# A change to a kernel

A Trainium2 kernel in raw Bass. Each change is traced through the code before it is run; then its result is given, and at the end why.

## The inputs

From the reference program:

~~~python
D_MODEL = 2048
BATCH = 1
SEQ = 256
DEPTH = 1
EPS = 1e-6
ROPE_THETA = 10000.0
Q_BLOCK = 128
MLA_HEADS = 8
MLA_Q_RANK = 768
MLA_KV_RANK = 512
MLA_NOPE = 128
MLA_ROPE = 64
MLA_V = 128
MLA_QK = MLA_NOPE + MLA_ROPE
DIFF_HEADS = 8
DIFF_HD = 64
DIFF_VD = 2 * DIFF_HD
PEER_HEADS = 8
PEER_NKEYS = 128
PEER_EXPERTS = PEER_NKEYS * PEER_NKEYS
PEER_QDIM = 256
PEER_HALF = PEER_QDIM // 2
PEER_TOPK = 16
PEER_CHUNK = 128
OFF_CQ = 0
OFF_CKV = OFF_CQ + MLA_Q_RANK
OFF_KR = OFF_CKV + MLA_KV_RANK
OFF_DQ = OFF_KR + MLA_ROPE
OFF_DK = OFF_DQ + DIFF_HEADS * 2 * DIFF_HD
OFF_DV = OFF_DK + DIFF_HEADS * 2 * DIFF_HD
OFF_GATE = OFF_DV + DIFF_HEADS * DIFF_VD
IN_COLS = OFF_GATE + 2 * D_MODEL
DEPTH_2 = 2
RET_HEADS = 4
RET_HEAD_DIM = D_MODEL // 2 // RET_HEADS
RET_WIDTH = RET_HEADS * RET_HEAD_DIM
CONV_WIDTH = D_MODEL - RET_WIDTH
CONV_K = 3
RET_CHUNK = 128
EVEN_IN = 4 * RET_WIDTH + 4 * CONV_WIDTH
ATTN_HEAD_DIM = 64
ATTN_Q_HEADS = D_MODEL // ATTN_HEAD_DIM
WINDOW = 128
def setup_inputs(seed=0):
    out = dict(first_inputs(seed))
    for name, value in second_inputs(seed + 1).items():
        if name != "x":
            out[name + "_2"] = value
    return out
def setup_inputs(seed=0):
    import zlib
    import numpy as np
    out = dict(_drawn_inputs(seed))
    spreads = {}
    factors = {'b_gate': 4.206,
     'g_cq': 5.305,
     'g_ckv': 3.95,
     'od_norm_w_2': 8.0,
     'od_q_norm_w_2': 8.0,
     'od_k_norm_w_2': 8.0,
     'od_sinks_2': 56.242}
    for name, (base, spread) in spreads.items():
        noise = np.random.default_rng([zlib.crc32(name.encode()), seed]).standard_normal(out[name].shape)
        drawn = base * np.exp(spread * noise) if base else spread * noise
        out[name] = __import__('jax').numpy.asarray(drawn.astype(out[name].dtype))
    for name, factor in factors.items():
        out[name] = (out[name] * factor).astype(out[name].dtype)
    return out
~~~

## The kernel

This version passes the check below. Parts that the changes do not touch are left out, as marked.

~~~python
from contextlib import ExitStack
import concourse.bass as bass
from concourse import mybir
import numpy as np
P = 128
T = 256
D = 2048
F32, F32R, U32 = mybir.dt.float32, mybir.dt.float32r, mybir.dt.uint32
ALU, ACT, AX = mybir.AluOpType, mybir.ActivationFunctionType, mybir.AxisListType
EPS = 1e-6
RAW_SLOTS = 4
SPLIT_SLOTS = 2
# ... lines 13 to 15 left out
H = 8
NOPE, ROPE, VD = 128, 64, 128
# ... lines 18 to 33 left out
GEMMS = {"w_narrow": (1, 8), "w_att": (8, 8), "w_gate": (8, 8), "w_uq": (3, 3), "w_ukv": (4, 2), "w_oa": (4, 4),
# ... lines 35 to 40 left out
def route_slot(g, step):
    if g == 0:
        return 17 + step
    return 51 + ROUTE_NEXT * (g - 1) + step * (ROUTE_NEXT - 2) // ROUTE_PAIR
# ... lines 45 to 50 left out
QP_BANKS = [(0, 1, 6, 7), (2, 3, 4, 5)]
# ... lines 52 to 58 left out
for _name, _ in STREAM:
# ... lines 60 to 67 left out
def build(nc, a, out, x2_dram, gates_dram):
    with ExitStack() as ctx:
        def sb(name, cols, dt=F32):
            return ctx.enter_context(nc.sbuf_tensor(name, [P, cols], dt))
        def sem(name):
            return ctx.enter_context(nc.semaphore(name))
# ... lines 74 to 87 left out
        ident = sb("ident", P)
# ... lines 89 to 99 left out
        sums = sb("sums", 16)
        rsum = sb("rsum", 16)
        lam = sb("lam", 4)
# ... lines 103 to 121 left out
        DD = at(26.5, 2, 3072)
# ... lines 123 to 126 left out
        O_D = DD[:, :, 0:1024]
        SQ_D = at(94.5, 2, 1024)
        O1 = at(115.5, 2, 1024)
# ... lines 130 to 139 left out
        S_D = [at(82.5 + 1.625 * k, 386) for k in range(3)]
        PT_D = [at(87.5 + 1.5 * k, 384) for k in range(2)]
# ... lines 142 to 147 left out
        REP = at(17, 2, P)
        QPT = at(50.5, 16, T)
# ... lines 150 to 204 left out
        O3 = at(98, 2, D)
        JUNK3 = at(52, 2, W)
        bank = [ctx.enter_context(nc.psum_tensor(f"bank{b}", [P, 512], F32)) for b in range(8)]
# ... lines 208 to 218 left out
        turned = sem("turned")
# ... lines 220 to 225 left out
        norm_root = sem("norm_root")
        tm_ready = sem("tm_ready")
        region_free = sem("region_free")
        act_in = sem("act_in")
        act_out = sem("act_out")
        x2_saved = sem("x2_saved")
# ... lines 232 to 237 stand in the diff
        rstd_taken = sem("rstd_taken")
        low_out = sem("low_out")
        score_out = sem("score_out")
        zero_ready = sem("zero_ready")
        gates_zeroed = sem("gates_zeroed")
        routed = sem("routed")
# ... lines 244 to 267 left out
        def _(sp):
# ... lines 269 to 291 left out
            def load_x(q, part=0, parts=1):
                n = W // parts
                s = slice(q * W + part * n, q * W + part * n + n)
                sp.dma_start(X[:, :, s], a["x"].rearrange("(t p) d -> p t d", p=P)[:, :, s])\
                  .then_inc(x_in[4 if part else q], 16)
            def store(c):
                s = slice(c * W, c * W + W)
# ... lines 299 to 331 left out
        def _(gp):
# ... lines 333 to 339 left out
            load(ident[:, :], a["ident"], 0)
# ... lines 341 to 364 left out
            for h in range(H):
# ... lines 366 to 368 left out
                for t in range(2):
                    for k in range(TOPK):
                        c = t * P + h * TOPK + k
                        gp.indirect_dma_start(cells, bass.IndirectOffsetOnAxis(ap=place[:, c:c + 1], axis=0),
                                              picked[:, c:c + 1], None, compute_op=ALU.add).then_inc(scattered, 16)
            gp.wait_ge(scattered, 16 * 2 * TOPK * H)
# ... lines 375 to 394 left out
            row("k_norm", KN, 9)
            row("sinks", SINKS, 9)
            load(COS3, a["cos64"], 9)
            load(SIN3, a["sin64"], 9)
            load(BAND, a["band"], 9)
        SIDE_N = {0: 16, 1: 96, 2: 48, 3: 16, 4: 32, 5: 16, 6: 64, 7: 16, 9: 96, 10: 64}
# ... lines 401 to 419 stand in the diff
               dict(units=[diff_unit(u) for u in range(2 * H)], scale=DIFF_SCALE, mask=CAUSAL, S=S_D, PT=PT_D,
                    score_banks=(4,), turn_banks=(5,), value_banks=(6, 7)),
               dict(units=[swa_unit(h) for h in range(AH)], scale=None, mask=BAND, S=S_3, PT=PT_3,
                    score_banks=(4,), turn_banks=(5,), value_banks=(6,))]
        def values_at(A, u):
            return bank[A["value_banks"][u % len(A["value_banks"])]][:, 0:2 * A["units"][u]["vd"]]
        def seg(S, qb, sink):
            o, n = (0, 128) if qb == 0 else (129, 256)
            return S[:, o:o + n + (1 if sink else 0)]
        def cols(v, k):
            return [v[:, t, k * 128:k * 128 + 128] for t in range(2)]
        TURNS = {
# ... lines 432 to 437 left out
            "oa": [cols(O1, k) for k in range(8)],
            "ob": [cols(O_D, k) for k in range(8)],
# ... lines 440 to 449 left out
            "o3": [cols(O3, k) for k in range(16)],
# ... lines 451 to 455 left out
        def _(pe):
            turns = Count()
            ready = Count()
            def turn_pair(pair):
# ... lines 460 to 463 left out
                for k, tile in enumerate(pair):
                    for t in range(2):
                        mm = pe.transpose(dst[:, k * T + t * P:k * T + t * P + P], tile[t], ident[:, :])
                mm.then_inc(turned, 1)
            def gemm_chunk(name, c, i, body, width=W, beside=None, slot=0, first_wait=None, feed=None):
                _, nb = GEMMS[name]
# ... lines 470 to 474 left out
                for q in range(nb):
# ... lines 476 to 481 left out
                    for kk in range(2):
                        there = 2 * b + kk + 1 if i is None else i * (2 * body * nb) + (2 * b + kk + 1)
                        k = 2 * home(name, q) + kk
                        s = slice(kk * width, kk * width + width)
                        first, last = q == 0 and kk == 0, q == nb - 1 and kk == 1
# ... lines 487 to 490 left out
                        for t in range(2):
                            pe.matmul(acc[t], xh[t], h_[:, s], start=first, stop=False)
                            pe.matmul(acc[t], xl[t], h_[:, s], start=False, stop=False)
                        pe.wait_ge(lo_ready, there)
                        for t in range(2):
                            mm = pe.matmul(acc[t], xh[t], l_[:, s], start=False, stop=last)
                        if width == W:
                            mm.then_inc(block_used, 1)
                    if width < W:
                        mm.then_inc(block_used, 2)
                    if beside is not None:
                        beside(slot + q)
            def feeder(name, wait):
                todo = list(enumerate(pairs(name)))
# ... lines 505 to 532 left out
            def attention_steps(k):
                A, s = ATT[k], att[k]
                U = A["units"]
                def scores(u):
                    nb = len(A["score_banks"])
                    if u >= nb:
                        pe.wait_ge(s["masked"], u - nb + 1)
                    dst = bank[A["score_banks"][u % nb]]
                    qk = U[u]["qk"]
                    for o, q0, k0, n in ((0, 0, 0, 128), (128, 128, 0, 256)):
                        for j, (q, kk) in enumerate(qk):
                            mm = pe.matmul(dst[:, o:o + n], q[:, q0:q0 + 128], kk[:, k0:k0 + n], start=j == 0,
                                           stop=j == len(qk) - 1)
                    mm.then_inc(s["scores"], 1)
                def turn_probs(u):
                    pe.wait_ge(s["exp"], u + 1)
                    nb = len(A["turn_banks"])
                    if u >= nb:
                        pe.wait_ge(s["taken"], u - nb + 1)
                    dst = bank[A["turn_banks"][u % nb]]
                    S = A["S"][u % 3]
                    for j, o in enumerate((0, 129, 257)):
                        mm = pe.transpose(dst[:, j * P:j * P + P], S[:, o:o + 128], ident[:, :])
                    mm.then_inc(s["turned"], 1)
                def values(u):
                    pe.wait_ge(s["taken"], u + 1)
                    nb = len(A["value_banks"])
                    if u >= nb:
                        pe.wait_ge(s["out"], u - nb + 1)
                    pt, dst, vd, v = A["PT"][u % 2], values_at(A, u), U[u]["vd"], U[u]["v"]
                    pe.matmul(dst[:, 0:vd], pt[:, 0:128], v[0], start=True, stop=True)
                    pe.matmul(dst[:, vd:2 * vd], pt[:, 128:256], v[0], start=True, stop=False)
                    pe.matmul(dst[:, vd:2 * vd], pt[:, 256:384], v[1], start=False, stop=True).then_inc(s["pv"], 1)
                return scores, turn_probs, values
            def attention(k):
                scores, turn_probs, values = attention_steps(k)
                n = len(ATT[k]["units"])
                for step in range(n + 3):
                    if step == 2:
                        pe.wait_ge(chunk_out, FIRST_CHUNK["w_oa"])
                    if step < n:
                        scores(step)
                    if 2 <= step < n + 2:
                        turn_probs(step - 2)
                    if step >= 3:
                        values(step - 3)
                    if step in (5, 7, 9):
                        turn_oa(step // 2 - 2)
            def turn_oa(j):
                pe.wait_ge(att[0]["out"], 2 * j + 2)
# ... lines 583 to 585 left out
            pe.transpose(bank[6][:, 0:16], gain_rows[64:80, :], ident[64:80, 64:80]).then_inc(gains_turned, 1)
            def x_there(j):
                if j == 1:
                    pe.wait_ge(x_in[4], 16)
                elif j % 2 == 0:
                    pe.wait_ge(x_in[j // 2], 16)
            gemm_chunk("w_narrow", 0, None, 0, width=320, first_wait=turned_from(turns.n), feed=feeder("h1", x_there))
# ... lines 593 to 599 stand in the diff
                if 16 <= slot < 24:
# ... lines 601 to 616 stand in the diff
            first_lat = turns.n - 4
            turn_pair(pairs("lat")[4])
            def beside_ukv(slot):
                if slot == 5:
                    pe.wait_ge(tm_ready, ready.next())
                if slot >= 5:
                    turn_pair(pairs("ob")[slot - 5])
# ... lines 624 to 655 left out
            def qp_scores(c):
# ... lines 657 to 659 left out
                for t in range(2):
                    for j in range(4):
                        mm = pe.matmul(bank[QP_BANKS[c % 2][t]][:, j * P:j * P + P], QPT[:, 4 * c + j, t * P:t * P + P],
                                       KEYS[:, j % 2], start=True, stop=True)
                    mm.then_inc(score_mm, 1)
            def beside_qp(slot):
                if slot in (13, 21, 29, 37):
                    qp_scores(slot // 8 - 1)
                if slot == 13:
                    pe.wait_ge(tm_ready, ready.next())
                    for t in range(2):
                        mm = pe.transpose(bank[7][:, t * P:t * P + P], REP[:, t], ident[:, :])
                    mm.then_inc(rstd_turned, 1)
            first_h2 = turns.n - 6
            feed = late_feeder("h2", x2_there)
            def high_by_tokens(acc, h_, s, k, first):
                pe.matmul(acc[:, :], h_[:, s], xt[:, qp_tile(k)].rearrange("p w t -> p (w t)"), start=first, stop=False)
            def low_by_tokens(acc, l_, s, k, last):
                return pe.matmul(acc[:, 0:T], l_[:, s], xt_hi[:, qp_tile(k)], start=False, stop=last)
            for c in range(4):
                for q in range(8):
# ... lines 681 to 694 left out
                    for kk in range(2):
                        parts = [slice(kk * W + n * P, kk * W + n * P + P) for n in range(4)]
# ... lines 697 to 700 left out
                        for n in range(4):
                            mm = low_by_tokens(bank[QP_BANKS[c % 2][n]], l_, parts[n], 2 * q + kk, q == 7 and kk == 1)
                        mm.then_inc(block_used, 1)
                    beside_qp(8 * c + q)
            def expert_u(j, i):
# ... lines 706 to 710 left out
                for q in range(2):
                    b = FIRST["w_u"] + 2 * j + q
                    h_, l_ = hi[b % 2], lo[b % 2]
                    for half in range(2):
# ... lines 715 to 717 left out
                        for kk in tiles:
                            high_by_tokens(bank[6 + g % 2], h_, slice(kk * P, kk * P + P), 8 * q + kk, 8 * q + kk == 0)
                        pe.wait_ge(lo_ready, there if i is None else i * 8 + there)
                        for kk in tiles:
                            mm = low_by_tokens(bank[6 + g % 2], l_, slice(kk * P, kk * P + P), 8 * q + kk,
                                               8 * q + kk == 15)
                        mm.then_inc(block_used, 1)
# ... lines 725 to 731 left out
            def expert_v(j, i, first, last):
                for q in range(2):
# ... lines 734 to 739 left out
                    for n in range(2):
                        there = 2 * b + n + 1 if i is None else i * 8 + (2 * b + n + 1)
                        acc = [bank[4 * t + 2 * q + n][:, :] for t in range(2)]
                        s = slice(n * W, n * W + W)
                        pe.wait_ge(hi_ready, there)
                        if first and q == 1 and n == 0:
                            pe.wait_ge(added, N_EXPERT_TILES)
                        for t in range(2):
                            pe.matmul(acc[t], wh[t], h_[:, s], start=first, stop=False)
                            pe.matmul(acc[t], wl[t], h_[:, s], start=False, stop=False)
                        pe.wait_ge(lo_ready, there)
                        for t in range(2):
                            mm = pe.matmul(acc[t], wh[t], l_[:, s], start=False, stop=last)
                        mm.then_inc(block_used, 1)
# ... lines 754 to 764 left out
            def ret_scores(h):
# ... lines 766 to 769 left out
                for o, k0, q0, n in ((0, 0, 0, 256), (256, 128, 128, 128)):
                    for j in range(2):
                        mm = pe.matmul(bank[4 + h % 2][:, o:o + n], T2[:, 8 + 2 * h + j, k0:k0 + 128],
                                       T2[:, 2 * h + j, q0:q0 + n], start=j == 0, stop=j == 1)
                mm.then_inc(ret_mm, 1)
# ... lines 775 to 821 left out
            scores, turn_probs, values = attention_steps(2)
            qk_turns = Count()
            def turn_qk(pair):
# ... lines 825 to 827 left out
                for k, tile in enumerate(pair):
                    for t in range(2):
                        mm = pe.transpose(bank[7][:, k * T + t * P:k * T + t * P + P], tile[t], ident[:, :])
                mm.then_inc(qk_turned, 1)
            def beside_oin(slot):
# ... lines 833 to 836 left out
                g, part = divmod(slot - 16, 8)
# ... lines 838 to 842 left out
                if 0 <= u < AH:
                    if u % 8 == 0:
                        pe.wait_ge(qk_taken, 2 + 2 * (u // 8 + 1))
                    scores(u)
                if 0 <= u - 3 < AH:
                    turn_probs(u - 3)
                if 0 <= u - 5 < AH:
                    values(u - 5)
# ... lines 851 to 861 left out
        def _(act):
# ... lines 863 to 867 left out
            def done(ins):
                ins.then_inc(act_step, 1)
                act.wait_ge(act_step, steps.next())
            def split(b, i=None, per=0, width=BLOCK, parts=2):
# ... lines 872 to 878 left out
                for part in range(parts):
# ... lines 880 to 884 left out
                    c = slice(part * width // parts, (part + 1) * width // parts)
                    act.activation(hi[d][:, c], raw[s][:, c], ACT.Copy).then_inc(hi_ready, 2 // parts)
# ... lines 887 to 909 left out
            def gain_pair(name, g, j):
                n = turns.next()
                act.wait_ge(turned, n)
                for e in range(2):
                    k = 2 * home(name, j) + e
                    ins = act.activation(xt_hi[:, k], bank[4 + n % 2][:, e * T:e * T + T], ACT.Copy,
                                         scale=gain[:, g + 2 * j + e:g + 2 * j + e + 1])
                ins.then_inc(turn_hi, 1)
            def plain_pair(name, j):
                n = turns.next()
                act.wait_ge(turned, n)
                k = 2 * home(name, j)
                act.activation(xt_hi[:, k:k + 2], bank[4 + n % 2][:, :].rearrange("p (k t) -> p k t", t=T), ACT.Copy)\
# ... lines 923 to 948 left out
            def attention_steps(k):
                A, s = ATT[k], att[k]
                U = A["units"]
                def exp(u):
                    act.wait_ge(s["masked"], u + 1)
                    S = A["S"][u % 3]
                    for qb in range(2):
                        v = seg(S, qb, U[u]["sink"] is not None)
                        j = 2 * (u % 8) + qb
                        ins = act.activation(v, v, ACT.Exp, bias=nmax[:, j:j + 1], accum_out=sums[:, j:j + 1])
                    ins.then_inc(s["exp"], 1)
                def take(u):
                    act.wait_ge(s["turned"], u + 1)
                    if u >= 2:
                        act.wait_ge(s["pv"], u - 1)
                    src = bank[A["turn_banks"][u % len(A["turn_banks"])]]
                    act.activation(A["PT"][u % 2], src[:, 0:384], ACT.Copy).then_inc(s["taken"], 1)
                return exp, take
            def attention(k):
                exp, take = attention_steps(k)
                n = len(ATT[k]["units"])
                for step in range(n + 2):
                    if step < n:
                        exp(step)
                    if step >= 2:
                        take(step - 2)
                    if step in (6, 8):
                        plain_pair("w_oa", step // 2 - 3)
# ... lines 977 to 980 left out
            for k, g in enumerate(("g_norm2", "g_even", "g_odd", "g_final")):
# ... lines 982 to 984 left out
            done(act.activation(root[:, 0:1], eps[:, 0:1], ACT.Copy))
            split(0, width=640, parts=1)
            act.wait_ge(gains_ready, 1)
            def head_att(slot):
# ... lines 989 to 993 left out
                    else:
                        act.wait_ge(squared, 1)
                    square(X[:, t], JUNK, ss[:, t:t + 1])
                if slot == 5:
                    act.wait_ge(squared, 2)
                    act.activation(root[:, 0:2], ss[:, 0:2], ACT.Sqrt, bias=eps[:, 0:1], scale=1.0 / D)\
# ... lines 1000 to 1006 stand in the diff
                    act.activation(lam[:, 2:4], lam[:, 0:2], ACT.Exp).then_inc(act_out, 1)
                if slot == 16:
# ... lines 1009 to 1020 stand in the diff
                turns.next()
            gemm("w_gate", tail=8, beside=beside_gate)
            plain_pair("w_ukv", 0)
            plain_pair("w_ukv", 1)
            def beside_uq(slot):
                if slot == 0:
# ... lines 1027 to 1032 left out
                if slot == 8:
                    group_root(ss2[:, 0:16], root[:, 0:16], VD)
# ... lines 1035 to 1058 left out
            def beside_qp(slot):
# ... lines 1060 to 1063 left out
                if slot in (15, 23, 31, 39):
                    c = slot // 8 - 1
                    for t in range(2):
                        act.wait_ge(score_mm, 2 * c + t + 1)
                        act.activation(SCORES[:, 16 * t + 4 * c:16 * t + 4 * c + 4].rearrange("p a b -> p (a b)"),
                                       bank[QP_BANKS[c % 2][t]][:, :], ACT.Copy, scale=rs_h2[:, t:t + 1])\
# ... lines 1070 to 1079 left out
            def take_low(j, i=None):
# ... lines 1081 to 1084 left out
                act.activation(u_low[j % 2], bank[6 + (FIRST_CHUNK["w_u"] + j) % 2][:, T:2 * T], ACT.Copy)\
# ... lines 1086 to 1107 left out
            def high_weights(j, i):
# ... lines 1109 to 1117 left out
                act.activation(w_hi[j % 2][:, :], src, ACT.Copy).then_inc(whi_ready, 1)
# ... lines 1119 to 1137 left out
            def beside_ein(slot):
# ... lines 1139 to 1147 left out
                if 73 <= slot < 77:
# ... lines 1149 to 1151 left out
                    act.activation(xt_hi[:, 2 * j:2 * j + 2], T2[:, 8 + 2 * j:10 + 2 * j], ACT.Copy).then_inc(conv_hi, 1)
                if slot == 79:
                    plain_pair("w_eout", 4)
            def head_ein(slot):
                if 2 <= slot < 10:
                    n, t = divmod(slot - 2, 2)
# ... lines 1158 to 1186 left out
            exp, take = attention_steps(2)
            def beside_oin(slot):
                if 0 <= slot - 27 < AH:
                    take(slot - 27)
                if 0 <= slot - 25 < AH:
                    exp(slot - 25)
# ... lines 1193 to 1202 left out
                g, part = divmod(slot - 16, 8)
# ... lines 1204 to 1224 left out
        def _(dve):
# ... lines 1226 to 1229 left out
            def done(ins):
                ins.then_inc(dve_step, 1)
                dve.wait_ge(dve_step, steps.next())
            def split(b, i=None, per=0, width=BLOCK, parts=2):
# ... lines 1234 to 1236 left out
                for part in range(parts):
                    there = 2 * b + (2 // parts) * (part + 1)
                    dve.wait_ge(hi_ready, there if i is None else i * (2 * per) + there)
                    c = slice(part * width // parts, (part + 1) * width // parts)
# ... lines 1241 to 1243 left out
            def gemm(name, take, head=0, tail=0, beside=None, beside_head=None, feed=None, spread=False):
# ... lines 1245 to 1249 left out
                def chunk(c, i):
# ... lines 1251 to 1266 left out
                    ins = take(c, i, 0, bank[2 * (g % 2)])
                    if spread:
                        owed.append(lambda: take(c, i, 1, bank[2 * (g % 2) + 1]).then_inc(chunk_out, 1))
                        return
                    ins = take(c, i, 1, bank[2 * (g % 2) + 1])
# ... lines 1272 to 1280 left out
            def span(c, i, o=0):
                return slice(o + c * W, o + c * W + W) if i is None else bass.ds(i * (2 * W) + (o + c * W), W)
# ... lines 1283 to 1309 left out
            def sum_squares(n):
                dve.wait_ge(squared, n)
                done(dve.tensor_reduce(ss[:, 0:2], ssq[:, 0:8].rearrange("p (t n) -> p t n", t=2), AX.X, ALU.add))
                dve.sem_inc(norm_in, 1)
            def root_to(dst):
                dve.wait_ge(norm_root, roots.next())
                done(dve.reciprocal(dst, root[:, 0:2]))
            def turn_halves(low, high, cols):
                n = turns.next()
                dve.wait_ge(turned, n)
                dve.tensor_copy(low, bank[4 + n % 2][0:64, 0:cols])
                dve.tensor_copy(high, bank[4 + n % 2][64:128, 0:cols]).then_inc(turn_out, 1)
            def turn_take(name, dst, j):
                k = len(pairs(name)[j])
                n = turns.next()
                dve.wait_ge(turned, n)
# ... lines 1326 to 1330 left out
            def norm(src, dst, gain, ask=True, ask_next=False):
                if ask:
                    dve.sem_inc(norm_in, 2)
                for t in range(2):
                    dve.wait_ge(norm_root, roots.next())
                    done(dve.reciprocal(rstd[:, t:t + 1], root[:, t:t + 1]))
# ... lines 1337 to 1340 left out
            def rope(src, dst, n, d, cos, sin, scratch):
# ... lines 1342 to 1348 left out
                for x in dst:
                    ins = dve.tensor_tensor(x, src, rot, ALU.add)
                done(ins)
            def heads(v, n):
                return v.rearrange("p (n d) -> p n d", n=n)
            def attention_steps(k):
                A, s = ATT[k], att[k]
                U = A["units"]
                def mask(u):
# ... lines 1358 to 1364 stand in the diff
                    scale = U[u]["norm"] or [A["scale"]] * 2
                    dve.scalar_tensor_tensor(out=S[:, 0:128], in0=acc[:, 0:128], scalar=scale[0],
                                             in1=A["mask"][:, 0:128], op0=ALU.mult, op1=ALU.add)
                    done(dve.scalar_tensor_tensor(out=S[:, 129:385], in0=acc[:, 128:384], scalar=scale[1],
                                                  in1=A["mask"][:, 128:384], op0=ALU.mult, op1=ALU.add))
                    for qb in range(2):
                        j = 2 * (u % 8) + qb
                        ins = dve.tensor_reduce(nmax[:, j:j + 1], seg(S, qb, sink is not None), AX.X, ALU.max,
                                                negate=True)
                    ins.then_inc(s["masked"], 1)
                def take(u):
                    dve.wait_ge(s["pv"], u + 1)
# ... lines 1377 to 1391 stand in the diff
                mask, take = attention_steps(k)
                n = len(ATT[k]["units"])
                for step in range(n + 3):
                    if step < n:
                        mask(step)
                    if step >= 3:
                        take(step - 3)
                    if step in (6, 8, 10):
                        plain_pair("w_oa", step // 2 - 3)
                dve.wait_ge(att[k]["out"], n)
            def gate(j):
                n, g = divmod(j, GATE_GROUP)
# ... lines 1404 to 1423 left out
                    for t in range(2):
                        v = CQV[:, t, 512:832]
                        ins = dve.tensor_scalar(v, v, rs_h1[:, t:t + 1], None, ALU.mult)
                    done(ins)
            def take_att(c, i, t, acc):
                dst = DD[:, t, span(c - 2, i)] if c >= 2 else CQV[:, t, 0:512] if c else CQV[:, t, 832:1344]
                return dve.tensor_scalar(dst, acc[:, :], rs_h1[:, t:t + 1], None, ALU.mult)
# ... lines 1431 to 1437 stand in the diff
                    dve.wait_ge(chunk_out, FIRST_CHUNK["w_gate"])
                if slot < 12:
                    t, part = divmod(slot, 6)
                    q = heads(DD[:, t, 0:2048], 32)
                    rot = heads(JUNK, 32)
                    h = slice(16 * (part % 2), 16 * (part % 2) + 16)
# ... lines 1444 to 1451 left out
                    if part in (4, 5):
                        done(dve.tensor_tensor(q[:, h], q[:, h], rot[:, h], ALU.add))
                if slot == 12:
# ... lines 1455 to 1459 left out
                    done(dve.tensor_reduce(lam[:, 0:2], JUNK[:, 0:128].rearrange("p (a d) -> p a d", a=2), AX.X,
                                           ALU.add))
# ... lines 1462 to 1467 left out
                if slot == 15:
                    dve.wait_ge(act_out, gives.next())
                    done(dve.tensor_tensor(lam[:, 0:1], lam[:, 3:4], lam[:, 2:3], ALU.subtract))
                    done(dve.tensor_scalar(lam[:, 0:1], lam[:, 0:1], -LAMBDA_INIT, None, ALU.add))
                if slot == 19:
                    norm(CQV[:, :, 0:QR], CQV[:, :, 0:QR], G_CQ, ask=False, ask_next=True)
                if slot == 24:
                    norm(CQV[:, :, 832:1344], CQV[:, :, 832:1344], G_CKV, ask=False)
                if 17 <= slot < 25:
                    j = slot - 17
                    if j < 4:
                        turn_take("diff", TT_D, j)
# ... lines 1480 to 1491 stand in the diff
                    plain_pair("w_uq", slot - 61)
            def take_gate(c, i, t, acc):
# ... lines 1494 to 1500 stand in the diff
            plain_pair("w_ukv", 0)
            plain_pair("w_ukv", 1)
            def beside_uq(slot):
                if slot < 4:
                    t = slot // 2
                    if slot % 2 == 0:
                        done(dve.tensor_tensor(SQ_D[:, t], O_D[:, t], O_D[:, t], ALU.mult))
                    else:
                        done(dve.tensor_reduce(ss2[:, 8 * t:8 * t + 8], heads(SQ_D[:, t], 8), AX.X, ALU.add))
                if slot == 4:
                    dve.sem_inc(norm_in, 1)
            def beside_ukv(slot):
                if slot == 1:
                    dve.wait_ge(norm_root, roots.next())
                    done(dve.reciprocal(rstd[:, 0:16], root[:, 0:16]))
                if 1 <= slot < 5:
                    t = (slot - 1) // 2
                    o = heads(O_D[:, t], 8)
# ... lines 1519 to 1534 left out
            def beside_ob(slot):
                if slot == 0:
                    for t in range(2):
                        rope(heads(CQV[:, t, 768:832], 1),
                             [KR2[:, t, 64 * w:64 * w + 64].unsqueeze(1) for w in range(2)], 1, 64, COS[:, t],
                             SIN[:, t], O1[:, 0])
                    dve.memset(KR_LOW[64:128, :], 0.0)
                    done(dve.memset(KR_HIGH[0:64, :], 0.0))
                if slot in (1, 2):
                    t = slot - 1
                    q = heads(QM[:, t], 8)[:, :, 128:192]
                    rope(q, [heads(QRO[:, t], 8)], 8, 64, COS[:, t], SIN[:, t], O1[:, 0])
# ... lines 1547 to 1564 left out
            def take_a(c, i, t, acc):
# ... lines 1566 to 1568 left out
                return dve.tensor_tensor(MERGED[:, t, s], g, GATES[:, t, D + c * W:D + c * W + W], ALU.add)
# ... lines 1570 to 1574 left out
            gemm("w_out", lambda c, i, t, acc: dve.tensor_tensor(X2[:, t, span(c, i)], acc[:, :], X2[:, t, span(c, i)],
                                                                  ALU.add),
# ... lines 1577 to 1579 left out
            def beside_qp(slot):
# ... lines 1581 to 1592 left out
                if 0 <= c < 4 and n < 4:
                    if n == 0:
                        dve.wait_ge(block_used, 2 * (FIRST["w_qp"] + 8 * (c + 1)))
                    dve.tensor_reduce(QPT[:, 4 * c + n],
                                      bank[QP_BANKS[c % 2][n]][:, :].rearrange("p (w t) -> p t w", w=2), AX.X, ALU.add).then_inc(qpt_out, 1)
                    if n == 3:
                        dve.sem_inc(chunk_out, 1)
            def top16(lists, v, v2, val, idx):
# ... lines 1601 to 1605 left out
                spots = list(enumerate(lists))
# ... lines 1607 to 1622 left out
            in_cell = lambda v, h: v.rearrange("p (t h k) -> p t h k", t=2, h=H)[:, :, h]
            wide = lambda v: v.unsqueeze(3).to_broadcast([P, 2, 16, 16])
            def route_head(h):
# ... lines 1626 to 1630 left out
                for t in range(2):
                    k = 16 * t + 2 * h
                    ins = dve.tensor_tensor(CAND[:, t].rearrange("p (a b) -> p a b", a=16),
                                            VALS[:, k].unsqueeze(2).to_broadcast([P, 16, 16]),
                                            VALS[:, k + 1].unsqueeze(1).to_broadcast([P, 16, 16]), ALU.add)
# ... lines 1636 to 1654 left out
                for half, pick in enumerate((PICK_A, PICK_B)):
# ... lines 1656 to 1660 left out
                for pick, dst in ((PICK_A, ROW), (PICK_B, COL)):
                    for t in range(2):
                        ins = dve.tensor_reduce(dst[:, t, 16 * h:16 * h + 16], pick[:, t], AX.X, ALU.add)
                done(ins)
                yield
                for t in range(2):
                    c = slice(t * P + 16 * h, t * P + 16 * h + 16)
                    ins = dve.tensor_scalar(place_f[:, c], ROW[:, t, 16 * h:16 * h + 16], float(T), token[:, t:t + 1],
                                            ALU.mult, ALU.add)
                done(ins)
                cell = in_cell(place_f, h)
                done(dve.scalar_tensor_tensor(out=cell, in0=COL[:, :, 16 * h:16 * h + 16], scalar=float(P * T), in1=cell,
                                              op0=ALU.mult, op1=ALU.add))
                dve.tensor_copy(in_cell(place[:, :], h), cell)
                yield
            def give_pair(g):
                dve.wait_ge(act_out, gives.n)
                for h in (2 * g, 2 * g + 1):
                    ins = dve.tensor_reduce(of_head(GS.unsqueeze(2), h), of_head(EXPG, h), AX.X, ALU.add)
                done(ins)
                for h in (2 * g, 2 * g + 1):
                    gs = of_head(GS.unsqueeze(2), h)
                    ins = dve.reciprocal(gs, gs)
# ... lines 1684 to 1688 left out
            def routing():
                done(dve.tensor_tensor(PICK_P, ident[:, :], iota[:, :], ALU.mult))
                done(dve.tensor_reduce(token[:, 0:1], PICK_P, AX.X, ALU.add))
                done(dve.tensor_scalar(token[:, 1:2], token[:, 0:1], float(P), None, ALU.add))
                for g in range(4):
                    step = 0
                    for h in (2 * g, 2 * g + 1):
                        for _ in route_head(h):
                            step += 1
                            yield g, step
                    give_pair(g)
                    step += 1
# ... lines 1701 to 1712 left out
            def add_u(j, i=None):
# ... lines 1714 to 1716 left out
                dve.tensor_tensor(dst, acc[:, 0:T], u_low[j % 2], ALU.add).then_inc(u_sum, 1)
# ... lines 1718 to 1744 left out
            def add_x2(n):
                for t in range(2):
                    s = slice(n * W, n * W + W)
                    dve.tensor_tensor(X3[:, t, s], bank[4 * t + n][:, :], H2[:, t, s], ALU.add).then_inc(x3_in, 1)
# ... lines 1749 to 1768 left out
            def beside_ein(slot):
# ... lines 1770 to 1772 left out
                if slot < 12:
                    t, part = divmod(slot, 6)
# ... lines 1775 to 1788 left out
                    if part == 5:
                        done(dve.tensor_tensor(q[:, :, h:RD], q[:, :, h:RD], sq2[:, :, h:RD], ALU.add))
# ... lines 1791 to 1806 left out
                if slot == 35:
                    done(dve.tensor_reduce(ss2[:, 0:8], sq2, AX.X, ALU.add))
                    dve.sem_inc(norm_in, 1)
                if slot == 37:
                    dve.wait_ge(norm_root, roots.next())
                    done(dve.reciprocal(rstd[:, 0:8], root[:, 0:8]))
                if slot in (37, 39):
                    h = slice(0, 4) if slot == 37 else slice(4, 8)
# ... lines 1815 to 1823 left out
                if 41 <= slot < 45:
                    n = turns.next()
                    j = slot - 41
                    dve.wait_ge(turned, n)
# ... lines 1828 to 1831 left out
                if 46 <= slot < 52:
                    tap, half = divmod(slot - 46, 2)
                    for k in range(4 * half, 4 * half + 4):
# ... lines 1835 to 1838 left out
                        else:
                            ins = dve.scalar_tensor_tensor(out=T2[:, k], in0=z, scalar=w, in1=T2[:, k], op0=ALU.mult,
                                                           op1=ALU.add)
# ... lines 1842 to 1847 left out
                if 71 <= slot < 75:
                    n = turns.next()
                    j = slot - 71
                    dve.wait_ge(turned, n)
# ... lines 1852 to 1868 left out
            def head_ein(slot):
# ... lines 1870 to 1876 left out
                if 10 <= slot < 14:
                    t, half = divmod(slot - 10, 2)
# ... lines 1879 to 1912 left out
            add_x3 = lambda c, i, t, acc: dve.tensor_tensor(X3[:, t, span(c, i)], acc[:, :], X3[:, t, span(c, i)],
                                                            ALU.add)
# ... lines 1915 to 1917 left out
            gemm("w_eout", lambda c, i, t, acc: dve.scalar_tensor_tensor(
                out=X3[:, t, span(c, i)], in0=X3[:, t, span(c, i)], scalar=rs_f[:, t:t + 1], in1=acc[:, :],
                op0=ALU.mult, op1=ALU.add), tail=4, beside=beside_eout,
                feed=feed_even)
            mask, take = attention_steps(2)
# ... lines 1923 to 1939 left out
            def beside_oin(slot):
                if 0 <= slot - 24 < AH:
                    mask(slot - 24)
                if 0 <= slot - 29 < AH:
                    take(slot - 29)
# ... lines 1945 to 1961 left out
                if slot == 9:
                    dve.wait_ge(sq_ready, 2)
                    for t in range(2):
                        ins = dve.tensor_reduce(ss3[:, t, 32:36], heads(SQ3[:, t, 0:256], 4), AX.X, ALU.add)
                    done(ins)
                    dve.sem_inc(norm_in, 1)
                if slot == 11:
                    dve.wait_ge(norm_root, roots.next())
                    done(dve.reciprocal(rs3[:, :, 32:36], rt3[:, :, 32:36]))
# ... lines 1971 to 1974 left out
                if slot in (12, 13):
# ... lines 1976 to 1981 left out
                    for w in range(2):
                        ins = dve.tensor_tensor(k3[:, :, w], k, rot, ALU.add)
# ... lines 1984 to 1988 left out
                g, part = divmod(slot - 16, 8)
                if 0 <= g < AKV:
# ... lines 1991 to 1996 left out
                    if part == 1:
                        dve.wait_ge(sq_ready, 2 * (g + 2))
                        for t in range(2):
                            ins = dve.tensor_reduce(ss3[:, t, 8 * g:8 * g + 8], heads(SQ3[:, t], 8), AX.X, ALU.add)
# ... lines 2001 to 2003 left out
                    if part in (2, 3):
                        t = part - 2
                        done(mul(q[t], COSQ[:, t].unsqueeze(1).to_broadcast([P, 8, 64])))
                        done(dve.tensor_tensor(q[t], q[t], rot[t], ALU.add))
                    if part == 3:
                        ready()
                        dve.wait_ge(norm_root, roots.next())
                        done(dve.reciprocal(rs, rt3[:, :, 8 * g:8 * g + 8]))
# ... lines 2012 to 2014 left out
                if slot in (63, 64, 68):
                    c = {63: 0, 64: 1, 68: 2}[slot]
                    dve.wait_ge(act_out, gives.next())
                    done(mul(O3[:, :, 512 * c:512 * c + 512], P3[:, :, 2560 + 512 * c:3072 + 512 * c]))
# ... lines 2019 to 2064 left out
def prepare(v):
# ... lines 2066 to 2068 left out
    att = np.concatenate([w_in[:, ckv:kr], w_in[:, cq:512], w_in[:, dq:gate]], 1)
# ... lines 2070 to 2105 left out
~~~

## The check

Each version is built for the chip and then run in the instruction-level simulator with its race detector on. The run must end, and the outputs must be finite and agree with the reference within bounds. A version can fail by a data race, a semaphore race, a deadlock, NaN or inf, wrong values, a read of memory that it has not written, or a refusal by the build. The simulator fills memory that was never written with NaN and refuses most reads of bytes that still belong to an earlier tile.

## Change 1, to the kernel above

~~~diff
--- before.py
+++ after.py
@@ -232,6 +232,7 @@
         out_saved = sem("out_saved")
         att = [{n: sem(f"att{k}_{n}") for n in ("scores", "masked", "exp", "turned", "taken", "pv", "out")}
                for k in range(3)]
+        mixed = sem("mixed")
         score_mm = sem("score_mm")
         qpt_out = sem("qpt_out")
         rstd_turned = sem("rstd_turned")
@@ -401,19 +402,19 @@
         def mla_unit(h):
             return dict(qk=[(TT[:, h], TT[:, 12 + h]), (TT[:, 8 + h // 2], KR_HIGH if h % 2 else KR_LOW)],
                         v=[KV[:, t, h * 256 + 128:h * 256 + 256] for t in range(2)],
-                        o=[O1[:, t, h * 128:h * 128 + 128] for t in range(2)], add=False, vd=128, sink=None,
+                        o=[O1[:, t, h * 128:h * 128 + 128] for t in range(2)], vd=128, sink=None,
                         norm=None)
         def diff_unit(u):
             h, w = u // 2, u % 2
             return dict(qk=[(TT_D[:, h], (K_HIGH if w else K_LOW)[:, h])],
                         v=[DD[:, t, 2048 + h * 128:2048 + h * 128 + 128] for t in range(2)],
-                        o=[O_D[:, t, h * 128:h * 128 + 128] for t in range(2)], add=w == 1, vd=128, sink=None,
+                        o=[O_D[:, t, h * 128:h * 128 + 128] for t in range(2)], vd=128, sink=None,
                         norm=None)
         def swa_unit(h):
             g = h // (AH // AKV)
             return dict(qk=[(T3[:, h // 2], KZ3[:, g, h % 2])],
                         v=[P3[:, t, 2304 + g * 64:2304 + g * 64 + 64] for t in range(2)],
-                        o=[O3[:, t, h * 64:h * 64 + 64] for t in range(2)], add=False, vd=64, sink=h,
+                        o=[O3[:, t, h * 64:h * 64 + 64] for t in range(2)], vd=64, sink=h,
                         norm=[RS3[:, 36 * t + h:36 * t + h + 1] for t in range(2)])
         ATT = [dict(units=[mla_unit(h) for h in range(H)], scale=MLA_SCALE, mask=CAUSAL, S=S_1, PT=PT_1,
                     score_banks=(0, 1), turn_banks=(2, 3), value_banks=(6, 7)),
@@ -593,7 +594,22 @@
             pe.wait_ge(side[10], SIDE_N[10])
             pe.transpose(bank[7][:, 0:64], gain_rows[0:64, :], ident[0:64, 0:64]).then_inc(gains_turned, 1)
             gemm("w_att", head=2)
-            scores, turn_probs, values = attention_steps(1)
+            diff_scores, _, _ = attention_steps(1)
+            def turn_mixed(h):
+                pe.wait_ge(mixed, h + 1)
+                if h >= 1:
+                    pe.wait_ge(att[1]["taken"], h)
+                for j, o in enumerate((0, 129, 257)):
+                    mm = pe.transpose(bank[5][:, j * P:j * P + P], S_D[2 * h % 3][:, o:o + 128], ident[:, :])
+                mm.then_inc(att[1]["turned"], 1)
+            def values_of(h):
+                pe.wait_ge(att[1]["taken"], h + 1)
+                if h >= 2:
+                    pe.wait_ge(att[1]["out"], h - 1)
+                pt, dst, v = PT_D[h % 2], values_at(ATT[1], h), ATT[1]["units"][2 * h]["v"]
+                pe.matmul(dst[:, 0:VD], pt[:, 0:128], v[0], start=True, stop=True)
+                pe.matmul(dst[:, VD:2 * VD], pt[:, 128:256], v[0], start=True, stop=False)
+                pe.matmul(dst[:, VD:2 * VD], pt[:, 256:384], v[1], start=False, stop=True).then_inc(att[1]["pv"], 1)
             def beside_gate(slot):
                 if slot == 16:
                     pe.wait_ge(tm_ready, ready.next())
@@ -601,16 +617,19 @@
                     turn_pair(pairs("diff")[slot - 16])
                 if slot == 25:
                     pe.wait_ge(turn_out, turns.n)
-                if slot >= 25:
-                    u, odd = divmod(slot - 25, 2)
-                    if not odd and u < 2 * H:
-                        scores(u)
-                    if odd and 0 <= u - 1 < 2 * H:
-                        turn_probs(u - 1)
-                    if odd and 0 <= u - 2 < 2 * H:
-                        values(u - 2)
+                if slot >= 25 and slot % 2 == 1:
+                    u = (slot - 25) // 2
+                    if u < 2 * H:
+                        diff_scores(u)
+                    h, step = divmod(u - 3, 2)
+                    if 0 <= h < H and step == 0:
+                        turn_mixed(h)
+                    h, step = divmod(u - 4, 2)
+                    if 0 <= h < H and step == 0:
+                        values_of(h)
                 if slot == 60:
                     pe.wait_ge(tm_ready, ready.next())
+                    pe.wait_ge(att[1]["taken"], H)
                 if slot >= 60:
                     turn_pair(pairs("lat")[slot - 60])
             gemm("w_gate", tail=8, beside=beside_gate)
@@ -1000,7 +1019,12 @@
                        .then_inc(norm_root, 1)
             gemm("w_narrow", feed=whole(lambda j: gain_pair("w_narrow", G_H1, j)))
             gemm("w_att", head=2, beside_head=head_att)
-            exp, take = attention_steps(1)
+            diff_exp, _ = attention_steps(1)
+            def take_mixed(h):
+                act.wait_ge(att[1]["turned"], h + 1)
+                if h >= 2:
+                    act.wait_ge(att[1]["pv"], h - 1)
+                act.activation(PT_D[h % 2], bank[5][:, 0:384], ACT.Copy).then_inc(att[1]["taken"], 1)
             def beside_gate(slot):
                 if slot == 14:
                     act.wait_ge(act_in, gives.next())
@@ -1009,12 +1033,12 @@
                     norm(CQV[:, :, 0:QR], QR)
                 if slot == 21:
                     norm(CQV[:, :, 832:1344], KVR)
-                if slot >= 27:
-                    u, odd = divmod(slot - 27, 2)
-                    if not odd and 0 <= u - 1 < 2 * H:
-                        take(u - 1)
-                    if not odd and u < 2 * H:
-                        exp(u)
+                h, step = divmod(slot - 32, 4)
+                if 0 <= h < H and step == 0:
+                    take_mixed(h)
+                u, odd = divmod(slot - 27, 2)
+                if 0 <= u < 2 * H and not odd:
+                    diff_exp(u)
                 if slot >= 61:
                     plain_pair("w_uq", slot - 61)
             for pair in pairs("diff"):
@@ -1358,7 +1382,7 @@
                     S, sink = A["S"][u % 3], U[u]["sink"]
                     dve.wait_ge(s["scores"], u + 1)
                     if u >= 3:
-                        dve.wait_ge(s["turned"], u - 2)
+                        dve.wait_ge(s["turned"], (u - 3) // 2 + 1 if k == 1 else u - 2)
                     acc = bank[A["score_banks"][u % len(A["score_banks"])]]
                     if sink is not None:
                         dve.tensor_copy(S[:, 128:386:257], SINKS[:, sink:sink + 1].to_broadcast([P, 2]))
@@ -1377,15 +1401,9 @@
                     j = 2 * (u % 8)
                     vd, o = U[u]["vd"], U[u]["o"]
                     done(dve.reciprocal(rsum[:, j:j + 2], sums[:, j:j + 2]))
-                    if U[u]["add"]:
-                        done(dve.tensor_scalar(rsum[:, j:j + 2], rsum[:, j:j + 2], lam[:, 0:1], None, ALU.mult))
                     for t in range(2):
                         acc = values_at(A, u)[:, t * vd:(t + 1) * vd]
-                        if U[u]["add"]:
-                            ins = dve.scalar_tensor_tensor(out=o[t], in0=acc, scalar=rsum[:, j + t:j + t + 1], in1=o[t],
-                                                           op0=ALU.mult, op1=ALU.add)
-                        else:
-                            ins = dve.tensor_scalar(o[t], acc, rsum[:, j + t:j + t + 1], None, ALU.mult)
+                        ins = dve.tensor_scalar(o[t], acc, rsum[:, j + t:j + t + 1], None, ALU.mult)
                     ins.then_inc(s["out"], 1)
                 return mask, take
             def attention(k):
@@ -1431,7 +1449,28 @@
             gemm("w_att", take_att, head=2, beside_head=head_att)
             dve.wait_ge(side[2], SIDE_N[2])
             mul = lambda v, w: dve.tensor_tensor(v, v, w, ALU.mult)
-            mask, take = attention_steps(1)
+            diff_mask, _ = attention_steps(1)
+            def mix(h):
+                dve.wait_ge(att[1]["exp"], 2 * h + 2)
+                j = 4 * (h % 4)
+                first, second = S_D[2 * h % 3], S_D[(2 * h + 1) % 3]
+                ratio = rsum[:, j + 2:j + 4]
+                done(dve.reciprocal(ratio, sums[:, j + 2:j + 4]))
+                done(dve.scalar_tensor_tensor(out=ratio, in0=ratio, scalar=lam[:, 0:1], in1=sums[:, j:j + 2],
+                                              op0=ALU.mult, op1=ALU.mult))
+                for qb, cols_ in enumerate((slice(0, 128), slice(129, 385))):
+                    ins = dve.scalar_tensor_tensor(out=first[:, cols_], in0=second[:, cols_],
+                                                   scalar=rsum[:, j + 2 + qb:j + 3 + qb], in1=first[:, cols_],
+                                                   op0=ALU.mult, op1=ALU.add)
+                ins.then_inc(mixed, 1)
+            def take_of(h):
+                dve.wait_ge(att[1]["pv"], h + 1)
+                j = 4 * (h % 4)
+                done(dve.reciprocal(rsum[:, j:j + 2], sums[:, j:j + 2]))
+                for t in range(2):
+                    ins = dve.tensor_scalar(ATT[1]["units"][2 * h]["o"][t], values_at(ATT[1], h)[:, t * VD:(t + 1) * VD],
+                                            rsum[:, j + t:j + t + 1], None, ALU.mult)
+                ins.then_inc(att[1]["out"], 1)
             def beside_gate(slot):
                 if slot == 0:
                     dve.wait_ge(side[1], SIDE_N[1])
@@ -1480,12 +1519,15 @@
                     else:
                         turn_halves(K_LOW[0:64, 2 * j - 8:2 * j - 6].rearrange("p a b -> p (a b)"),
                                     K_HIGH[64:128, 2 * j - 8:2 * j - 6].rearrange("p a b -> p (a b)"), 2 * T)
-                if slot >= 26:
-                    u, odd = divmod(slot - 26, 2)
-                    if not odd and u < 2 * H:
-                        mask(u)
-                    if odd and 0 <= u - 2 < 2 * H:
-                        take(u - 2)
+                u, odd = divmod(slot - 26, 2)
+                if 0 <= u < 2 * H and not odd:
+                    diff_mask(u)
+                h, step = divmod(slot - 31, 4)
+                if 0 <= h < H and step == 0:
+                    mix(h)
+                h, step = divmod(slot - 34, 4)
+                if 0 <= h < H and step == 0:
+                    take_of(h)
                 if slot == 25:
                     ready()
                 if slot >= 61:
@@ -1494,7 +1536,7 @@
                 return dve.scalar_tensor_tensor(out=GATES[:, t, span(c, i)], in0=acc[:, :], scalar=rs_h1[:, t:t + 1],
                                                 in1=B_GATE[:, span(c, i)], op0=ALU.mult, op1=ALU.add)
             gemm("w_gate", take_gate, tail=8, beside=beside_gate)
-            dve.wait_ge(att[1]["out"], 2 * H)
+            dve.wait_ge(att[1]["out"], H)
             dve.wait_ge(chunk_out, FIRST_CHUNK["w_uq"])
             dve.sem_inc(act_in, 1)
             gives.next()
~~~

### Trace

1. Hunks in order.
- A new semaphore `mixed`.
- The `add` key leaves the three unit builders.
- PE: `turn_mixed(h)` and `values_of(h)` replace per-unit turns and values (banks 5, 6, 7, `S_D`, `PT_D`). Slots move, and slot 60 gains `wait_ge(att[1]["taken"], H)`.
- ACT: `take_mixed(h)` at slot 32+4h, `diff_exp(u)` at 27+2u.
- DVE `mask`: the reuse wait becomes `(u - 3) // 2 + 1` for k == 1.
- DVE `take`: the `add` branches go.
- DVE: new `mix(h)` at 31+4h and `take_of(h)` at 34+4h, using `rsum`, `sums`, `lam`; masks stay at 26+2u.
- The final DVE wait becomes `out >= H`.

2. Names. The printed users of `add` were in `take`, and both are removed. `VD`, `H`, `S_D`, `PT_D`, `ATT` and `values_at` are in the enclosing scopes. In the DVE's `beside_gate`, `h` is a slice in slots below 12 and is rebound only afterwards. The printed slices between `slot < 12` and the new lines use `h` only there. Closed.

3. Arithmetic. Before, the output was P1·V/s1 + lam·P2·V/s2. `mix` forms ratio = (1/s2)·lam·s1 and first = P1 + ratio·P2; `take_of` multiplies by 1/s1. The result is algebraically the same. Each row block has its own ratio: `enumerate((slice(0, 128), slice(129, 385)))` pairs qb 0 with `rsum[j+2]` and qb 1 with `rsum[j+3]`. These ranges equal `seg` without a sink, and the turns read 0:128, 129:257 and 257:385. Column 128 is never read. Both units of a head share v and o, so `units[2 * h]` supplies both correctly.

4. Indices of `sums`. `diff_exp(u)` writes j = 2·(u%8)+qb. For h=0: units 0, 1 give 0–1 and 2–3. For h=5: units 10, 11 give 4–5 and 6–7, and `4 * (h % 4)` is 4. For h=7: 12–13 and 14–15. Is a sum overwritten before `take_of(h)` reads it? Unit 2h+8 writes it, after `masked >= 2h+9`; that mask is at DVE slot 42+4h, behind `take_of(h)` at 34+4h, whose reciprocal sits inside `done`. Ordered. `nmax` column reuse: mask(u+8) waits a `turned` count that implies `mixed`, hence at least u+6 exps. Ordered.

5. Score slots, three of them, unit u in u%3.
- mask(3) reuses slot 0, first of head 0: `turned >= 1`, issued after PE read it.
- mask(4) reuses slot 1, second of head 0: `turned >= 1`, which follows `mixed`, so `mix(0)` is finished.
- mask(5) reuses slot 2, first of head 1: `turned >= (5-3)//2+1 = 2`.
- mask(15) reuses slot 0 from unit 12, first of head 6: 12//2+1 = 7.

`turn_mixed(h)` reads `S_D[2 * h % 3]`, which is `first`, after `mixed >= h+1`. `mix` reads both exps after `exp >= 2h+2`.

6. Do the slots wait on one another in a circle? First head:
- PE 25, 27, 29, 31 issue scores 0–3. scores(3) needs `masked >= 3`, from DVE 30.
- ACT 27 and 29 do exps 0 and 1.
- DVE 31 `mix(0)` needs `exp >= 2`.
- PE 31: u=3, `divmod(0,2)` gives `turn_mixed(0)`, needing `mixed >= 1`.
- ACT 32 needs `turned >= 1`.
- DVE 32 mask(3) needs `scores >= 4` and `turned >= 1`, both from PE 31.
- PE 33 scores(4) needs `masked >= 4`, then `values_of(0)` needs `taken >= 1`.
- DVE 34: mask(4), then `take_of(0)` needs `pv >= 1`.

Middle, h=3: DVE 43 mix, PE 43 turn, ACT 44 take, DVE 44 mask(9) needing `turned >= 4`, PE 45 values, DVE 46 take. Every edge goes forward.

7. PE waits on DVE in the same slot number, 31+4h. Could DVE be held by PE before reaching it? With two split slots, writing block 31 needs block 29 consumed, and even block 33 needs only block 31. `gemm_chunk` increments `block_used` on the matmul, before `beside(slot + q)`, so PE has released block 31 already. The slots 31, 39, 47, 55 end chunks. The DVE chunk's wait before its `take` is left out; the printed `beside_qp` tests chunk completion through `block_used`, which would be met already. No printed line makes the circle.

8. Last head, h=7: DVE 59, PE 59 (u=17), ACT 60, PE 61 (u=18), DVE 62; `w_gate` is (8, 8), so slots 0–63. All eight run. At PE 60 `taken >= 8` waits for ACT 60, which needs `turned >= 8` from PE 59 and `pv >= 6` from PE 53. ACT's splits up to block 62 need at most block 60, consumed before PE's beside. It proceeds. The `lat` turns at ACT 61 and DVE 61 come after.

9. PSUM. Bank 4: one score in flight, via `masked`; before `lat` turns use it, `mixed >= 8` implies sixteen exps and so sixteen masks. Bank 5: `taken >= h` before each turn, and `taken >= H` before `lat`; the earlier `diff` turns close with `turn_out` at slot 25. Banks 6 and 7 alternate by h, with `out >= h-1` for h≥2. h=2 needs out 1, which is head 0, the bank's former user. The Trainium skill's PSUM page says a `first_mm` clears bits over the whole bank, not data; columns 0:128 are complete before the second start, so that is harmless.

10. `PT_D[h % 2]`: h=2 needs `pv >= 1`, which is head 0. Correct. O_D is written over q columns already turned in slots 16–23, as `turn_out` was awaited before the first score.

11. Same-engine order on DVE. The Vector page warns that a small statistic used by the next op is stale without a semaphore. In `mix` both the reciprocal and the ratio are inside `done`; in `take_of` the reciprocal is. The two final updates touch disjoint columns and the last carries the increment. All inputs are in SBUF from partition 0, the scalars fp32 [P,1]; `take_of` has one PSUM input. `lam[:, 0]` is finished at slot 15 under `done`.

12. Final count: eight `take_of` increments meet `out >= H`, and the later read of O_D by DVE follows. Whether a left-out line waits for `att[1]["out"]` at 16 is not shown.

13. Weighing: the riskiest new access is `mix` rewriting `first` in place while masks recycle three slots; `turned >= (u - 3) // 2 + 1` together with `mixed` closes it. The same-slot PE-to-DVE wait is the next concern, and printed increments support it. No fault was followed to a failure, so a pass is forecast.

Verdict before the run: it passes the check (chance of passing: 87 in 100).

### Result

The version passed the check. It also gave the right result on a Trainium2 chip.

## Why change 1 passed

A near version failed with a data race:

~~~text
PsumBankConflict: PSUM bank conflict (core 0): Activation READ(bank5) and the earlier PE WRITE(bank5) both use PSUM bank 5, partitions 0-31, and nothing orders them: the earlier instruction is PE instruction #1743 and engine Activation is only synchronized with PE instructions through #1727.
Prior Instruction I-3666 :  PE Matmult out=[dt.float32@bank5_set+384:[[512, 128], [1, 128]]] in=[dt.float32@ident_set:[[128, 128], [1, 128]], dt.float32@hall_set+5568:[[32768, 128], [1, 128]]] start_tensor_calc=True stop_tensor_calc=True is_transpose=True tile_size=(128, 128) tile_position=(0, 0)  update:S[turned]++1
[cut]
~~~

From that version to this one:

~~~diff
--- before.py
+++ after.py
@@ -630,4 +630,5 @@
                 if slot == 60:
                     pe.wait_ge(tm_ready, ready.next())
+                    pe.wait_ge(att[1]["taken"], H)
                 if slot >= 60:
                     turn_pair(pairs("lat")[slot - 60])
~~~

The easiest place to break is bank 5 at the end of `w_gate`. `turn_mixed(7)` writes it on PE at slot 59 and `take_mixed(7)` reads it on ACT at slot 60. The `lat` transposes begin on PE at slot 60 and use banks 4 and 5.

Before the change, `values(15)` ran at slot 60, ahead of `turn_pair`, and its `wait_ge(s["taken"], u + 1)` asked for 16. The new `values_of(7)` comes at slot 61, too late for the first `lat` pair. The added `pe.wait_ge(att[1]["taken"], H)` asks for all 8 copies before that pair is turned.

The near version differs by that line alone. Its message names an Activation read of bank 5 and an earlier PE transpose into bank 5 that increments `turned`, the semaphore of `turn_pair`; `turn_mixed` increments `att[1]["turned"]`. The pair is likely `take_mixed(7)` and the `lat` pair of slot 60, since slot 61 passes `values_of(7)` first.

The deciding rule is in the message, and the Trainium skill's PSUM page agrees: two engines may not use one bank and quadrant unordered.

The trace in hindsight. The forecast was right. Step 9 decided it: "`taken >= H` before `lat`" is exactly the order whose absence raised the near version's conflict. Step 8 had already placed PE and ACT both at slot 60 and `values_of(7)` at 61.

Step 13 named the in-place `mix` as the riskiest access; the shown near failure is on bank 5, which step 9 had closed.

Step 7 rested on a left-out DVE wait and step 12 on left-out lines about `out`. The pass settles both for the simulator: no circle, and no later wait that eight increments fail to meet. The chip run gave the right result too.

To carry over. When a change moves or thins out the steps of a pipeline, list the waits that the moved steps carried for the next user of the same PSUM bank. Here the last `values` call had also held back the `lat` transposes, and its new slot came one too late.
